# A change to a kernel

A Trainium2 kernel in raw Bass. Each change is traced through the code before it is run; then its result is given, and at the end why.

## The inputs

From the reference program:

~~~python
D_MODEL = 1024
BATCH = 1
SEQ = 512
DEPTH = 2
HG_HEADS = 4
HG_DIM = 128
HG_WIDTH = HG_HEADS * HG_DIM
HG_CHUNK = 64
NSA_HEADS = 8
NSA_KV_HEADS = 2
NSA_GROUP = NSA_HEADS // NSA_KV_HEADS
NSA_DIM = 64
NSA_WIDTH = NSA_HEADS * NSA_DIM
NSA_KV_WIDTH = NSA_KV_HEADS * NSA_DIM
CMP_LEN = 32
CMP_STRIDE = 16
CMP_HIDDEN = 256
SLC_LEN = 64
SLC_TOP = 16
SLC_QBLOCK = 32
WINDOW = 512
SWA_QBLOCK = 128
N_BRANCH = 3
MIX_WIDTH = HG_WIDTH + NSA_WIDTH
D_FF = ((8 * D_MODEL + 3 * 256 - 1) // (3 * 256)) * 256
ROPE_THETA = 10000.0
RMS_EPS = 1e-6
NEG = -1e30
FORCED_SCORE = 1e9
IN_SPLITS = (HG_WIDTH, HG_WIDTH, HG_WIDTH, HG_WIDTH, NSA_WIDTH,
             NSA_KV_WIDTH, NSA_KV_WIDTH, NSA_KV_WIDTH, NSA_KV_WIDTH, NSA_KV_WIDTH, NSA_KV_WIDTH,
             NSA_HEADS * N_BRANCH)
IN_WIDTH = sum(IN_SPLITS)
IN_SPLIT_POINTS = tuple(int(v) for v in np.cumsum(IN_SPLITS)[:-1])
DEPTH_2 = 1
HEAD_DIM = 64
FOX_HEADS = 8
FOX_WIDTH = FOX_HEADS * HEAD_DIM
DIFF_HEADS = 4
def setup_inputs(seed=0):
    out = dict(first_inputs(seed))
    for name, value in second_inputs(seed + 1).items():
        if name != "x":
            out[name + "_2"] = value
    return out
def setup_inputs(seed=0):
    import zlib
    import numpy as np
    out = dict(_drawn_inputs(seed))
    spreads = {}
    factors = {'hg_lb_logits': 5.621,
     'q_gain': 4.261,
     'k_gain': 4.115,
     'cmp_pe_k': 3.168,
     'g_mix_2': 3.455,
     'b_fgate_2': 4.58,
     'lambda_q2_2': 3.255,
     'lambda_k2_2': 8.0,
     'g_diff_sub_2': 7.875,
     'g_cross_2': 8.0,
     'g_mem_2': 8.0,
     'g_ffn_2': 2.915,
     'b_group_2': 8.0,
     'b_expert_2': 8.0,
     'g_final_2': 2.757}
    for name, (base, spread) in spreads.items():
        noise = np.random.default_rng([zlib.crc32(name.encode()), seed]).standard_normal(out[name].shape)
        drawn = base * np.exp(spread * noise) if base else spread * noise
        out[name] = __import__('jax').numpy.asarray(drawn.astype(out[name].dtype))
    for name, factor in factors.items():
        out[name] = (out[name] * factor).astype(out[name].dtype)
    return out
~~~

## The kernel

This version passes the check below. Parts that the changes do not touch are left out, as marked.

~~~python
from contextlib import ExitStack
import numpy as np
import concourse.bass as bass
from concourse import mybir
F32 = mybir.dt.float32
F32R = mybir.dt.float32r
BF16 = mybir.dt.bfloat16
I32 = mybir.dt.int32
ALU = mybir.AluOpType
ACT = mybir.ActivationFunctionType
AX = mybir.AxisListType
P = 128
T = 512
D = 1024
KO = D // P
QT = T // P
# ... lines 17 to 20 left out
FFC = FF // P
RING = 4
MEM = 256
NEXP = 32
TB = 64
# ... lines 26 to 36 left out
T_LAYER = 108
# ... lines 38 to 44 left out
M_MIX, M_MEM, M_CROSS, M_FFN, M_SUB, M_FREQ, M_BF, M_WF, M_LAM, M_WGE, M_BGE, M_IOTA, M_E, M_P, M_Q, M_END = (
    0, 8, 16, 24, 32, 33, 34, 35, 99, 355, 643, 679, 807, 839, 840, 848)
OVB = OVER + 1
NBLK = NEXP + OVB + 2
EMPTY = 8192.0
# ... lines 50 to 53 left out
EV = dict(
    tile=T_LAYER,
    whi=T_LAYER, split=T_LAYER,
# ... lines 57 to 70 left out
    silu=FFC, act=FFC, scaled=2 * FFC, sqadd=2,
# ... lines 72 to 74 left out
def build(nc, ring_w, xT_in, cols_in, misc_in, tabs_in, masks_in, par_in, sel_in, pos_in, memT_in, gfin_in,
          w_gate, w_up, w_down, hm_dram, y_dram, out):
    ctx = ExitStack()
    with ctx:
        def sb(name, shape, dt=F32):
            return ctx.enter_context(nc.sbuf_tensor(name, shape, dt))
        PS = ctx.enter_context(nc.psum_tensor("PS", [P, 8, 512], F32))
        xT = sb("xT", [P, KO, T])
        def aliased(dt, *shapes):
            with ExitStack() as scope:
                return [scope.enter_context(nc.sbuf_tensor(name, shape, dt)) for name, shape in shapes]
        xh, xl = aliased(F32R, ("xh", [P, KO, T]), ("xl", [P, KO, T]))
        xraw = sb("xraw", [P, 2 * KO * T])
        xn = xraw[:, 0:KO * T].rearrange("p (a b) -> p a b", b=T)
# ... lines 89 to 95 stand in the diff
        misc_all = sb("misc_all", [P, DEPTH, MISC])
        misc = sb("misc", [P, MISC])
        tabs_r, = aliased(F32R, ("tabs_r", [P, 2 * T]))
        tabs = sb("tabs", [P, 2 * T])
        mats = sb("mats", [P, 5 * P + 1])
        maskb = sb("maskb", [P, K_GRAM + 8 * P], BF16)
        eps = sb("eps", [P, 4])
        grp = eps[:, 2:4]
        sq2 = sb("sq2", [P, 2, T])
        lnb = sb("lnb", [P, T])
        cos, sin = tabs[:, 0:T], tabs[:, T:2 * T]
        ones_d, ones_h, ones_64, rotm, ident = (mats[:, i * P:i * P + P] for i in range(5))
# ... lines 108 to 152 left out
        weight = dict(G=(arena[:, 8192:12288], arena[:, 0:4096]), U=(arena[:, 12288:16384], arena[:, 4096:8192]),
                      D=(arena[:, 16384:20480], xraw[:, KO * T:]))
        yg = [at_(1024 * i, D) for i in range(2 * QT)]
        xtok = ring
        xflat = xT[:, :, :].rearrange("p a b -> p (a b)")
        xg = (xflat[:, 0:D], xflat[:, D:2 * D])
        ysb = (xflat[:, 2 * D:3 * D], xflat[:, 3 * D:4 * D])
        xgT = [xn[:, u, :].rearrange("p (a b) -> p a b", b=TB) for u in range(2)]
        turned = PS[:, 0:2, :].rearrange("p c (a b) -> p (c a) b", b=P)
        sil, hid_tok = xn[TB:P, 2, :], xn[TB:P, 3, :]
        hT = [xn[:, 4, 4 * TB * u:4 * TB * u + 4 * TB].rearrange("p (a b) -> p a b", b=TB) for u in range(2)]
        ftmp = sb("ftmp", [P, 2, T])
        ekb_r, = aliased(F32R, ("ekb_r", [P, 4, T]))
        ekb = sb("ekb", [P, 4, T])
        ebuf, kdb = ekb[:, 0:2, :], ekb[:, 2:4, :]
        ebl = sb("ebl", [P, 4, 4])
        gmask = maskb[:, K_GRAM:K_GRAM + 8 * P]
        one = sb("one", [P, 1])
# ... lines 171 to 176 stand in the diff
        hsb = (rrs[:, 0, :], rrs[:, 1, :])
        Pr = (rrs[:, 0, :], rrs[:, 1, :], lnb)
        PTs = (sq2[:, 0, :], sq2[:, 1, :])
        DB = ekb[:, :, :].rearrange("p (v a) (g s) -> p v a g s", a=2, g=2)
        hid = sb("hid", [P, 2, 2, 62])
        kcr = sb("kcr", [P, 32])
        nmx = sb("nmx", [P, 4, 4])
        Lt = sb("Lt", [P, 2, 24])
        Rc = sb("Rc", [P, 24])
        gates = sb("gates", [P, QT, 24])
# ... lines 187 to 198 left out
        v_ch = ctx.enter_context(nc.semaphore("v_ch"))
        g_ch = ctx.enter_context(nc.semaphore("g_ch"))
        NIN = 4
        par = misc_all[:, :, :].rearrange("p a b -> p (a b)")
# ... lines 203 to 213 left out
        lg = tabs[:, 0:144].rearrange("p (q e) -> p q e", e=36)
        em, oh1, oh2, rnk, tmpe = (tabs[:, 144 + 128 * i:272 + 128 * i].rearrange("p (q e) -> p q e", e=NEXP)
                                   for i in range(5))
        rt = tabs[:, 784:1024]
        pos = sb("pos", [P, 2, QT])
        wts = sb("wts", [P, 2, QT])
        slot8 = sb("slot8", [P, 3, 2 * QT])
        idxi = sb("idxi", [P, 2], I32)
        idyi = sb("idyi", [P, 2], I32)
        hidf = hid[:, :, :, :].rearrange("p a b c -> p (a b c)")
        hid_i = hidf.bitcast(I32).unsqueeze(2)
        tabx, taby = hid_i[0:TB, 0:NBLK, :], hid_i[0:TB, NBLK:2 * NBLK, :]
        ovi = sb("ovi", [P, 24], I32)
        Ab = hidf[:, 2 * NBLK + TB:2 * NBLK + 2 * TB].bitcast(BF16).rearrange("p (q e) -> p q e", e=NEXP)
        sq2b = sq2[:, :, :].rearrange("p a b -> p (a b)").bitcast(BF16)
        rankoh = sq2b[:, 0:8 * TB].rearrange("p (j s) -> p j s", s=TB)
        blkoh = sq2b[:, 8 * TB:8 * TB + 24 * NBLK].rearrange("p (j c b) -> p j c b", c=3, b=NBLK)
        reach = ftmp[:, 0, 0:8 * (NBLK + 1)].rearrange("p (j b) -> p j b", b=NBLK + 1)
# ... lines 232 to 243 stand in the diff
        def dma_of(i, u):
            v = (i + u // 2) * 16 + 16
            return max(v, 0) if isinstance(v, int) else v
        def blocks(eng, body, first, end):
            body(first // 2, 0, False, True)
            body(first // 2, 1, True, True)
            with eng.Fori(first // 2 + 1, end // 2 - 1) as i:
# ... lines 251 to 258 left out
        def nsa_items():
            items = []
            for qt in range(QT):
                q = slice(qt * P, qt * P + P)
                cmp, full = [], ([], [])
                for g in range(2):
                    half = slice(64 * g, 64 * g + 64)
# ... lines 266 to 291 left out
        def causal_item(kind, qt, q, kk, pv, L, extra=()):
# ... lines 293 to 295 left out
        def block2_items():
            items = []
            for qt in range(QT):
                qs, n = slice(qt * P, qt * P + P), P * (qt + 1)
                this = []
                for h in range(8):
                    half = slice(64 * (h % 2), 64 * (h % 2) + 64)
# ... lines 303 to 306 left out
                for i in range(4):
                    for c in range(2):
                        half = slice(64 * c, 64 * c + 64)
# ... lines 310 to 324 left out
        def cross_items(k0, t0):
            items = []
            for qt in range(QT):
                this = []
                for h in range(4):
                    half = slice(64 * (h % 2), 64 * (h % 2) + 64)
# ... lines 331 to 385 left out
        def _(sp):
            sp.dma_start(xT[:, :, :], xT_in.rearrange("c p t -> p c t")).then_inc(s_in, 16)
            sp.dma_start(mats[:, :], tabs_in[:, 2 * T:2 * T + 5 * P + 1]).then_inc(s_in, 16)
            sp.dma_start(cols[:, :, :], cols_in).then_inc(s_in, 16)
            sp.dma_start(misc_all[:, :, :], misc_in).then_inc(s_in, 16)
            def load_tiles(first, end):
                with sp.Fori(first // RING, end // RING) as i:
                    for s in range(RING):
                        sp.wait_ge(sems["tile"], i * RING + (s + 1))
                        sp.dma_start(ring[:, s, :], ring_w[i * RING + s]).then_inc(slot[s], 16)
            load_tiles(0, RING)
            sp.dma_start(tabs[:, :], tabs_in[:, 0:2 * T]).then_inc(s_tab, 16)
            sp.dma_start(maskb[:, :].bitcast(mybir.dt.uint16), masks_in).then_inc(s_tab, 16)
            load_tiles(RING, PARAMS2_AT)
            sp.dma_start(par[:, 0:M_END], par_in).then_inc(sems["b_in"], 16)
            sp.dma_start(gtmp[:, 0:T].bitcast(I32), pos_in).then_inc(sems["b_in"], 16)
# ... lines 402 to 429 stand in the diff
                    load_down(i, u - 1, i * 2 + (u - 1))
            load_down(NEXP // 2 - 1, 1, NEXP - 1)
            sp.wait_ge(MS["ro"], 1)
            with overflow(sp):
                ex = [sp.value_load(ovi[0:1, j:j + 1], min_val=0, max_val=NEXP - 1) for j in range(OVB)]
                i = NEXP // 2
                for j in range(OVB):
                    load_gu(i, j, ex[j])
                    if j:
                        load_down(i, j - 1, ex[j - 1])
                load_down(i, OVB - 1, ex[OVB - 1])
                sp.wait_ge(MS["yd"][(OVB - 2) % 2], dma_of(i, OVB - 2))
                sp.wait_ge(MS["yd"][(OVB - 1) % 2], dma_of(i, OVB - 1))
            sp.wait_ge(MS["yd"][0], dma_of(NEXP // 2 - 1, 0))
            sp.wait_ge(MS["yd"][1], dma_of(NEXP // 2 - 1, 1))
            for qt in range(QT):
                for k in range(2):
                    sp.dma_start(yg[2 * qt + k], y_dram[k, qt]).then_inc(MS["yg"][qt], 16)
            for qt in range(QT):
                sp.wait_ge(MS["ff"], qt + 1)
                sp.dma_start(out[qt], yg[2 * qt]).then_inc(s_out, 16)
            sp.wait_ge(s_out, 16 * QT)
        @block.gpsimd
        def _(pool):
            def split(base, t, second=None):
# ... lines 455 to 458 left out
                pool.sem_inc(g_ch, 1)
                nc.gpsimd.tensor_scalar(hi, ring[:, t % RING, :], 1.0, 0.0, ALU.mult, ALU.add
                                        ).then_inc(sems["whi"], 1)
                pool.wait_ge(sems["whi"], base + (t + 1))
                nc.gpsimd.tensor_tensor(wlo[:, t % RING, :], ring[:, t % RING, :], hi, ALU.subtract
                                        ).then_inc(sems["split"], 1)
            def unsplit(base, t):
                pool.wait_ge(slot[t % RING], base * (16 // RING) + 16 * (t // RING + 1))
                pool.wait_ge(sems["split"], base + t)
                pool.sem_inc(sems["whi"], 1)
                pool.sem_inc(sems["split"], 1)
# ... lines 470 to 504 left out
            with pool.Fori(0, (B_WO + 4 - B_GA) // 4) as j:
                for u in range(4):
                    split(j * 4 + DEPTH * T_LAYER, B_GA + u)
# ... lines 508 to 513 stand in the diff
                nc.gpsimd.tensor_copy(idxi[0:TB, u % 2:u % 2 + 1], tabx[:, i * 2 + u, :]).then_inc(MS["gx"], 1)
                pool.wait_ge(MS["gx"], lin(i, u, 1, 1))
                pool.sem_inc(MS["go"], 1)
                pool.indirect_dma_start(xg[u % 2][0:TB, :], None, hm_dram, bass.IndirectOffsetOnAxis(
                    ap=idxi[0:TB, u % 2:u % 2 + 1], axis=0), bounds_check=T - 1, oob_is_err=False
                    ).then_inc(MS["xg"][u % 2], 16)
            def scatter(i, u, last=False):
                if last:
                    pool.wait_ge(MS["yd"][u % 2], dma_of(i, u - 2))
# ... lines 523 to 525 left out
                pool.sem_inc(MS["go"], 1)
                nc.gpsimd.tensor_copy(idyi[0:TB, u % 2:u % 2 + 1], taby[:, i * 2 + u, :]).then_inc(MS["gy"], 1)
                pool.wait_ge(MS["gy"], lin(i, u, 1, 1))
                if last:
                    pool.wait_ge(MS["yea"], lin(i, u, 1, 1))
                    pool.wait_ge(MS["yev"], lin(i, u, 1, 1))
                pool.sem_inc(MS["go"], 1)
                pool.indirect_dma_start(y_dram.rearrange("k q p d -> (k q p) d"), bass.IndirectOffsetOnAxis(
                    ap=idyi[0:TB, u % 2:u % 2 + 1], axis=0), ysb[u % 2][0:TB, :], None, bounds_check=2 * T - 1, oob_is_err=False
# ... lines 535 to 542 stand in the diff
                    scatter(i, u - 1)
            blocks(pool, moe_g, 0, NEXP)
            scatter(NEXP // 2 - 1, 1, True)
            pool.wait_ge(MS["yd"][0], dma_of(NEXP // 2 - 1, 0))
            pool.wait_ge(MS["yd"][1], dma_of(NEXP // 2 - 1, 1))
            with overflow(pool):
                blocks(pool, moe_g, NEXP, NEXP + OVB)
                scatter((NEXP + OVB) // 2 - 1, 1, True)
                pool.wait_ge(MS["yd"][0], dma_of((NEXP + OVB) // 2 - 1, 0))
                pool.wait_ge(MS["yd"][1], dma_of((NEXP + OVB) // 2 - 1, 1))
        @block.scalar
        def _(act_e):
# ... lines 555 to 559 left out
            def norm_rstd(l, n, hn, m, mem=False):
# ... lines 561 to 576 left out
                nc.scalar.activation(rstd[:, 0:w], lnb[:, 0:w], ACT.Exp, scale=-0.5).then_inc(sems["rstd"], 1)
# ... lines 578 to 581 left out
            def late_norm(l):
# ... lines 583 to 589 left out
                nc.scalar.activation(lnb[:, :], PS[:, 4, :], ACT.Ln, bias=eps[:, 0:1]).then_inc(a_ch, 1)
                act_e.wait_ge(a_ch, a_step())
                nc.scalar.activation(rstd[:, :], lnb[:, :], ACT.Exp, scale=-0.5).then_inc(sems["rstd"], 1)
# ... lines 593 to 624 left out
            def step(l, kind, i):
# ... lines 626 to 632 left out
                elif kind == "gate_h":
                    ln_exp_tables()
                    act_e.wait_ge(sems["f"], nth("f", l, i + 1))
                    nc.scalar.activation(ftmp[:, i % 2, :], ftmp[:, i % 2, :], ACT.Ln).then_inc(sems["ln"], 1)
                elif kind == "scan":
# ... lines 638 to 642 left out
                    nc.scalar.activation(kdb[:, i % 2, :], kdb[:, i % 2, :], ACT.Exp).then_inc(sems["kqexp"], 1)
# ... lines 644 to 740 left out
                            nc.scalar.activation(sq2[:, u, :], ftmp[:, u, :], ACT.Silu).then_inc(sems["silu"], 1)
# ... lines 742 to 744 left out
            def step2(kind, i):
# ... lines 746 to 771 left out
                elif kind == "flog":
# ... lines 773 to 776 left out
                    nc.scalar.activation(qg[0:8, 0, :], lnb[0:8, :], ACT.Abs).then_inc(a_ch, 1)
                    act_e.wait_ge(a_ch, a_step())
                    nc.scalar.activation(qg[0:8, 0, :], qg[0:8, 0, :], ACT.Exp, scale=-1.0).then_inc(a_ch, 1)
# ... lines 780 to 810 left out
            def attend(l, items):
                ln_exp_tables()
                for s in range(len(items) + 5):
# ... lines 814 to 835 left out
                    if "t3" in it:
                        act_e.wait_ge(sems["tr"], nth("tr", l, it["t3"] + 1))
# ... lines 838 to 861 left out
            act_e.wait_ge(sems["b_in"], 48)
            for kind, i in STEPS2:
                step2(kind, i)
# ... lines 865 to 871 stand in the diff
                nc.scalar.activation(dst, PS[:, 4 + g % 4, :], ACT.Identity).then_inc(MS["te"], 1)
                if g < 8 and half:
                    act_e.wait_ge(MS["te"], g + 1)
# ... lines 875 to 884 stand in the diff
                nc.scalar.activation(xgT[u % 2], turned[:, :, 0:TB], ACT.Identity).then_inc(MS["xea"], 1)
            def silu(i, u):
                act_e.wait_ge(MS["gm"], lin(i, u, 2, 2))
                act_e.wait_ge(MS["hm"], lin(i, u, 1, 0))
                nc.scalar.activation(sil, PS[0:TB, 2, :], ACT.Silu).then_inc(MS["sl"], 1)
            def y_a(i, u, bank=5):
                act_e.wait_ge(MS["useD"], lin(i, u, 2, 2))
# ... lines 892 to 899 stand in the diff
            blocks(act_e, moe_a, 0, NEXP)
            y_a(NEXP // 2 - 1, 1, 2)
            with overflow(act_e):
# ... lines 903 to 906 left out
            for qt in range(QT):
                act_e.wait_ge(MS["fa"], qt + 1)
                nc.scalar.activation(yg[2 * qt + 1], yg[2 * qt], ACT.Square, accum_out=small[:, qt:qt + 1]
# ... lines 910 to 917 left out
        def _(v):
            ch = {"base": 0, "n": 0}
            def v_step():
                ch["n"] += 1
                return ch["base"] + ch["n"]
            def low_parts(l, m):
                for c in range(KO):
                    v.wait_ge(sems["xh"], nth("xh", l, 8 * m + c + 1))
                    nc.vector.tensor_tensor(xl[:, c, :], xr[:, c, :], xh[:, c, :], ALU.subtract
                                            ).then_inc(sems["xn"], 1)
# ... lines 928 to 934 left out
            def step(l, kind, i):
# ... lines 936 to 987 left out
                elif kind == "gram":
# ... lines 989 to 995 left out
                    nc.vector.tensor_reduce(AT[:, i, :], gtmp[:, :].rearrange("p (l t) -> p t l", t=P),
                                            AX.X, ALU.add).then_inc(sems["at"], 1)
                    v.wait_ge(sems["at"], nth("at", l, i + 1))
# ... lines 999 to 1109 left out
                            v.wait_ge(sems["silu"], l * FFC + j * 2 + (u + 1))
# ... lines 1111 to 1292 left out
                                                   ).then_inc(sems["xn"], 1)
# ... lines 1294 to 1306 left out
            def nsa_combine(l, last):
                qt, part = last
                b, bank = ((1, 5), (0, 7), (2, 6))[part]
# ... lines 1310 to 1335 left out
            def attend(l, items, combine):
                for s in range(len(items) + LAG_V):
# ... lines 1338 to 1345 left out
                                v.wait_ge(sems["tr"], nth("tr", l, it["t3"] + 1))
# ... lines 1347 to 1365 left out
                    if it:
                        t = it["t"]
                        v.wait_ge(sems["tr"], nth("tr", l, t + 1))
# ... lines 1369 to 1432 left out
            v.sem_inc(sems["tile"], RING)
            v.sem_inc(sems["evac"], 2)
            v.sem_inc(sems["rrstd"], 1)
            v.sem_inc(sems["rope"], 1)
            v.sem_inc(sems["h"], 8)
            v.sem_inc(sems["act"], 2)
# ... lines 1439 to 1451 left out
            small_parts(par[:, M_WF:M_WF + 64], 64)
            for kind, i in STEPS2:
                step2(kind, i)
            tt, ts, red = nc.vector.tensor_tensor, nc.vector.tensor_scalar, nc.vector.tensor_reduce
            E_ = par[:, M_E:M_E + NEXP]
            def over(x, shape):
                return (x.unsqueeze(2) if x.shape[1] == shape[0] and shape[0] != shape[1] else x.unsqueeze(1)
                        ).broadcast_to([P, *shape])
            gm, gs, prm, v1, v2, dd = (rt[:, 16 + 4 * j:20 + 4 * j] for j in (0, 2, 3, 4, 5, 1))
            e1 = dd
# ... lines 1462 to 1467 stand in the diff
            v.wait_ge(v_ch, v_step())
            red(gm, g4, AX.X, ALU.max).then_inc(v_ch, 1)
            v.wait_ge(v_ch, v_step())
            ge = rt[:, 0:16].rearrange("p (q g) -> p q g", g=4)
            tt(ge, g4, gm.unsqueeze(2).broadcast_to([P, 4, 4]), ALU.subtract).then_inc(MS["rq"], 1)
            goh = tmpe[:, 0, 0:16].rearrange("p (q g) -> p q g", g=4)
            pri = tmpe[:, 0, 16:32].rearrange("p (q g) -> p q g", g=4)
            ts(desc, E_, -1.0, 32.0, ALU.mult, ALU.add).then_inc(v_ch, 1)
            v.wait_ge(v_ch, v_step())
            tt(pri, g4, gm.unsqueeze(2).broadcast_to([P, 4, 4]), ALU.is_equal).then_inc(v_ch, 1)
            v.wait_ge(v_ch, v_step())
            tt(pri, pri, desc[:, 0:4].unsqueeze(1).broadcast_to([P, 4, 4]), ALU.mult).then_inc(v_ch, 1)
            v.wait_ge(v_ch, v_step())
            red(prm, pri, AX.X, ALU.max).then_inc(v_ch, 1)
            v.wait_ge(v_ch, v_step())
            tt(goh, pri, prm.unsqueeze(2).broadcast_to([P, 4, 4]), ALU.is_equal).then_inc(v_ch, 1)
            v.wait_ge(v_ch, v_step())
            ts(goh, goh, -1.0, 1e30, ALU.add, ALU.mult).then_inc(v_ch, 1)
# ... lines 1486 to 1495 left out
            def first_best(vmax, oh):
                red(vmax, em[:, :, :], AX.X, ALU.max).then_inc(v_ch, 1)
                v.wait_ge(v_ch, v_step())
                tt(tmpe[:, :, :], em[:, :, :], bc(vmax), ALU.is_equal).then_inc(v_ch, 1)
                v.wait_ge(v_ch, v_step())
                tt(tmpe[:, :, :], tmpe[:, :, :], row(desc), ALU.mult).then_inc(v_ch, 1)
                v.wait_ge(v_ch, v_step())
                red(prm, tmpe[:, :, :], AX.X, ALU.max).then_inc(v_ch, 1)
                v.wait_ge(v_ch, v_step())
                tt(oh[:, :, :], tmpe[:, :, :], bc(prm), ALU.is_equal).then_inc(v_ch, 1)
                v.wait_ge(v_ch, v_step())
            first_best(v1, oh1)
            nc.vector.scalar_tensor_tensor(out=em[:, :, :], in0=oh1[:, :, :], scalar=-2e30, in1=em[:, :, :],
                                                 op0=ALU.mult, op1=ALU.add).then_inc(v_ch, 1)
            v.wait_ge(v_ch, v_step())
# ... lines 1511 to 1529 stand in the diff
            v.wait_ge(v_ch, v_step())
            ts(ovc, cnt, 1.0 / TB, -0.5 / TB, ALU.mult, ALU.add).then_inc(v_ch, 1)
            v.wait_ge(v_ch, v_step())
            more = gtmp[:, 0:7 * NEXP].rearrange("p (e j) -> p e j", j=7)
            tt(more, ovc.unsqueeze(2).broadcast_to([P, NEXP, 7]), E_[:, 1:8].unsqueeze(1).broadcast_to([P, NEXP, 7]),
               ALU.is_ge).then_inc(v_ch, 1)
            v.wait_ge(v_ch, v_step())
            red(ovc, more, AX.X, ALU.add).then_inc(v_ch, 1)
# ... lines 1538 to 1542 left out
            tt(ovs, incl, ovc, ALU.subtract).then_inc(v_ch, 1)
            v.wait_ge(v_ch, v_step())
            tt(addr, ovs, E_, ALU.subtract).then_inc(v_ch, 1)
            v.wait_ge(v_ch, v_step())
            ts(addr, addr, float(NEXP - 1), float(TB), ALU.add, ALU.mult).then_inc(v_ch, 1)
            v.wait_ge(v_ch, v_step())
            ts(tmpe[:, :, :], ps_rank, float(TB) - 0.5, None, ALU.is_ge).then_inc(v_ch, 1)
            v.wait_ge(v_ch, v_step())
            tt(tmpe[:, :, :], tmpe[:, :, :], row(addr), ALU.mult).then_inc(v_ch, 1)
            v.wait_ge(v_ch, v_step())
            tt(rnk[:, :, :], tmpe[:, :, :], ps_rank, ALU.add).then_inc(v_ch, 1)
            v.wait_ge(v_ch, v_step())
            ts(addr, E_, float(TB), None, ALU.mult).then_inc(v_ch, 1)
            v.wait_ge(v_ch, v_step())
            tt(rnk[:, :, :], rnk[:, :, :], row(addr), ALU.add).then_inc(v_ch, 1)
            v.wait_ge(v_ch, v_step())
            for k, oh in enumerate((oh1, oh2)):
                tt(tmpe[:, :, :], rnk[:, :, :], oh[:, :, :], ALU.mult).then_inc(v_ch, 1)
                v.wait_ge(v_ch, v_step())
                red(pos[:, k, :], tmpe[:, :, :], AX.X, ALU.add).then_inc(v_ch, 1)
# ... lines 1563 to 1566 left out
            ts(quot, pos8, 1.0 / TB, None, ALU.mult).then_inc(v_ch, 1)
            v.wait_ge(v_ch, v_step())
            tt(reach[:, :, :], quot.unsqueeze(2).broadcast_to([P, 8, NBLK + 1]),
               iota[:, 0:NBLK + 1].unsqueeze(1).broadcast_to([P, 8, NBLK + 1]), ALU.is_ge).then_inc(v_ch, 1)
            v.wait_ge(v_ch, v_step())
            red(blkno, reach[:, :, 1:], AX.X, ALU.add).then_inc(v_ch, 1)
            v.wait_ge(v_ch, v_step())
            nc.vector.scalar_tensor_tensor(out=rank8, in0=blkno, scalar=-float(TB), in1=pos8,
                                           op0=ALU.mult, op1=ALU.add).then_inc(v_ch, 1)
            v.wait_ge(v_ch, v_step())
            tt(inblk[:, :, :], reach[:, :, 0:NBLK], reach[:, :, 1:], ALU.subtract).then_inc(v_ch, 1)
            v.wait_ge(v_ch, v_step())
            for j in range(8):
                ts(rankoh[:, j, :], iota[:, 0:TB], rank8[:, j:j + 1], None, ALU.is_equal)
            nc.vector.tensor_copy(blkoh[:, :, 0, :], inblk[:, :, :])
# ... lines 1582 to 1587 stand in the diff
            def er(x):
                return x.unsqueeze(1).broadcast_to([P, 16, NEXP])
            tt(j8, jj, er(ovs), ALU.is_ge).then_inc(v_ch, 1)
            v.wait_ge(v_ch, v_step())
            tt(j8b, jj, er(incl), ALU.is_lt).then_inc(v_ch, 1)
            v.wait_ge(v_ch, v_step())
            tt(j8, j8, j8b, ALU.mult).then_inc(v_ch, 1)
            v.wait_ge(v_ch, v_step())
            tt(j8, j8, er(E_), ALU.mult).then_inc(v_ch, 1)
            v.wait_ge(v_ch, v_step())
            red(small[:, 0:16], j8, AX.X, ALU.add).then_inc(v_ch, 1)
            v.wait_ge(v_ch, v_step())
# ... lines 1600 to 1621 stand in the diff
                tt(hid_tok, sil, PS[TB:P, 3, :], ALU.mult).then_inc(MS["hm"], 1)
            def hidden_turned(i, u):
                v.wait_ge(MS["th"], lin(i, u, 1, 1))
                v.wait_ge(MS["useD"], lin(i, u, 2, -2))
                nc.vector.tensor_copy(hT[u % 2], PS[:, 4, 0:4 * TB].rearrange("p (a b) -> p a b", b=TB)
                                      ).then_inc(MS["hc"], 1)
            def y_v(i, u, bank=6):
                v.wait_ge(MS["useD"], lin(i, u, 2, 2))
                v.wait_ge(MS["yd"][(u - 2) % 2], dma_of(i, u - 2))
                nc.vector.tensor_copy(ysb[u % 2][0:TB, T:D], PS[TB:2 * TB, bank, :]).then_inc(MS["yev"], 1)
# ... lines 1632 to 1648 left out
            v.wait_ge(MS["te"], 16)
            v.wait_ge(MS["gf"], 16)
            for qt in range(QT):
                v.wait_ge(MS["yg"][qt], 32)
# ... lines 1653 to 1662 left out
        def _(pe):
            mm = nc.tensor.matmul
# ... lines 1665 to 1670 left out
            def feature_major(l, out, t, wait, wait_low=None):
# ... lines 1672 to 1680 left out
                for c in range(KO):
                    pe.wait_ge(sems["xn"], nth("xn", l, (wait if wait_low is None else wait_low) + c + 1))
# ... lines 1683 to 1692 left out
                        pe.wait_ge(sems["at"], nth("at", l, 16))
# ... lines 1694 to 1719 left out
                        pe.wait_ge(sems["at"], nth("at", l, i - 1))
# ... lines 1721 to 1898 left out
                            pe.wait_ge(sems["xn"], nth("xn", l, 8 + c + 1))
# ... lines 1900 to 1915 left out
                        pe.wait_ge(sems["xn"], nth("xn", l, 16))
# ... lines 1917 to 2010 left out
            def turn_mix(l, it):
# ... lines 2012 to 2015 left out
                ins.then_inc(sems["tr"], 1)
# ... lines 2017 to 2032 left out
            def attend(l, items):
                nb = banks(items)
                queue = [it for it in items if it and it["kind"] != "mix"]
                for s in range(len(items) + LAG_V):
# ... lines 2037 to 2047 left out
                    if it:
# ... lines 2049 to 2054 left out
                        else:
# ... lines 2056 to 2059 left out
                            ins.then_inc(sems["tr"], 1)
                    it = items[s - LAG_V] if 0 <= s - LAG_V < len(items) else None
                    if it and it["kind"] != "mix":
                        pe.wait_ge(sems["pt"], nth("pt", l, it["t"] + 1))
                        if it.get("first", 0):
                            pe.wait_ge(sems["ofree"], nth("ofree", l, it["first"]))
# ... lines 2066 to 2100 left out
                    step(l, kind, i)
            pe.wait_ge(sems["b_in"], 48)
            for kind, i in STEPS2:
                step2(kind, i)
# ... lines 2105 to 2119 stand in the diff
                src = xn if g < 8 else xT
                for c in range(4):
# ... lines 2122 to 2136 stand in the diff
            ins.then_inc(MS["tb"], 1)
            def turn_x(i, u):
                pe.wait_ge(MS["xg"][u % 2], dma_of(i, u))
                pe.wait_ge(MS["xea"], lin(i, u, 1, 0))
                for c in range(KO):
                    ins = nc.tensor.transpose(PS[:, c // 4, (c % 4) * P:(c % 4) * P + P],
                                              xg[u % 2][:, c * P:c * P + P], ident)
                ins.then_inc(MS["xt"], 1)
            def gate_up(i, u):
                pe.wait_ge(MS["xea"], lin(i, u, 1, 1))
                pe.wait_ge(MS["hm"], lin(i, u, 1, 0))
                for h in range(2):
                    pe.wait_ge(MS["wG"][2 * (u % 2) + h], (i + u // 2) * 16 + 16)
                    pe.wait_ge(MS["wU"][2 * (u % 2) + h], (i + u // 2) * 16 + 16)
# ... lines 2151 to 2156 left out
            def turn_h(i, u):
                pe.wait_ge(MS["hm"], lin(i, u, 1, 1))
                pe.wait_ge(MS["hc"], lin(i, u, 1, 0))
                for c in range(4):
                    ins = mm(PS[:, 4, c * TB:c * TB + TB], hid_tok[:, c * P:c * P + P], ident[TB:P, TB:P],
                             start=True, stop=True)
                ins.then_inc(MS["th"], 1)
            def down(i, u, quarters=range(4), bank=5):
                pe.wait_ge(MS["hc"], lin(i, u, 1, 1))
# ... lines 2166 to 2184 stand in the diff
                    down(i, u - 1, range(2))
# ... lines 2186 to 2192 stand in the diff
                pe.wait_ge(MS["yea"], lin(NEXP // 2 - 1, 1, 1, 1))
                pe.wait_ge(MS["yev"], lin(NEXP // 2 - 1, 1, 1, 1))
                blocks(pe, moe_p, NEXP, NEXP + OVB)
# ... lines 2196 to 2235 left out
def ring_tiles(a):
    out = np.zeros((NTILES, P, 1024), np.float32)
    for l in range(DEPTH):
# ... lines 2239 to 2258 left out
        first = a["w_out"][l][0:4 * P].reshape(4, P, 4, 2, P)
# ... lines 2260 to 2328 left out
def constants():
    half = 32
# ... lines 2331 to 2352 left out
    for qt in range(QT):
# ... lines 2354 to 2363 left out
def kernel(**inputs):
# ... lines 2365 to 2387 left out
    hm_dram = nc.dram_tensor("hm_dram", (T, D), F32, kind="Internal").ap()
# ... lines 2389 to 2393 left out
~~~

## The check

Each version is built for the chip and then run in the instruction-level simulator with its race detector on. The run must end, and the outputs must be finite and agree with the reference within bounds. A version can fail by a data race, a semaphore race, a deadlock, NaN or inf, wrong values, a read of memory that it has not written, or a refusal by the build. The simulator fills memory that was never written with NaN and refuses most reads of bytes that still belong to an earlier tile.

## Change 1, to the kernel above

~~~diff
--- before.py
+++ after.py
@@ -89,7 +89,8 @@
         xr = xraw[:, KO * T:].rearrange("p (a b) -> p a b", b=T)
         wlo, = aliased(F32R, ("wlo", [P, RING, 1024]))
         ring = sb("ring", [P, RING, 1024])
-        whi = sb("whi", [P, 2, 1024], F32R)
+        whi, = aliased(F32R, ("whi", [P, 2, 1024]))
+        whi_f = sb("whi_f", [P, 2, 1024])
         wsm = sb("wsm", [P, 2, 7 * 24 + P], F32R)
         cols = sb("cols", [P, DEPTH, NCOL])
         lcol = sb("lcol", [P, NCOL])
@@ -171,6 +172,7 @@
         gtmp = sb("gtmp", [P, 8 * P])
         xs, = aliased(F32R, ("xs", [P, 2, 2, T]))
         qgn = sb("qgn", [P, 4, T])
+        first_down = (whi_f[:, :, :].rearrange("p a b -> p (a b)"), qgn[:, :, :].rearrange("p a b -> p (a b)"))
         qg, qnb = qgn[:, 0:2, :], qgn[:, 2:4, :]
         rrs = sb("rrs", [P, 2, T])
         rstd = rrs[:, 0, :]
@@ -232,12 +234,12 @@
         inblk = ftmp[:, 1, 0:8 * NBLK].rearrange("p (j b) -> p j b", b=NBLK)
         hsilu = ftmp[:, 0, :]
         MS = {k: ctx.enter_context(nc.semaphore("m_" + k)) for k in (
-            "go", "gx", "gy", "lgT", "lgs", "tr", "te", "hd", "lg", "rq", "rp", "A", "rk", "ro", "oh",
+            "go", "gx", "gy", "lgT", "lgs", "lgv", "tr", "te", "hd", "lg", "rq", "rp", "A", "rk", "ro", "oh",
             "tb", "ti", "xt", "xea", "sl", "hm", "th", "hc", "yea", "yev", "gf", "fa", "fs",
             "ff",
             "gm", "useD")}
         MS.update({k: [ctx.enter_context(nc.semaphore(f"m_{k}{u}")) for u in range(n)]
-                   for k, n in (("xg", 2), ("wG", 4), ("wU", 4), ("wD", 4), ("yd", 2), ("yg", QT))})
+                   for k, n in (("xg", 2), ("wG", 4), ("wU", 4), ("wD", 4), ("wS", 2), ("yd", 2), ("yg", QT))})
         def lin(i, u, mult=1, c=0):
             v = i * (2 * mult) + (u * mult + c)
             return max(v, 0) if isinstance(v, int) else v
@@ -402,28 +404,32 @@
             sp.dma_start(memn[:, :, :], memT_in).then_inc(sems["b_in"], 16)
             load_tiles(PARAMS2_AT, NTILES)
             sp.wait_ge(sems["xs"], nth("xs", DEPTH, 8))
-            def load(w, i, u, e, h):
-                if not (isinstance(i, int) and i == 0):
+            def load(w, i, u, e, h, free=False):
+                if not free:
                     sp.wait_ge(MS["useD" if w == "D" else "gm"], lin(i, u, 2, h - 3))
                 half = slice(2048 * h, 2048 * h + 2048)
                 src = {"G": w_gate, "U": w_up, "D": w_down}[w][e]
                 sp.dma_start(weight[w][u % 2][:, half], src[:, half]).then_inc(MS["w" + w][2 * (u % 2) + h], 16)
-            def load_gu(i, u, e):
+            def load_gu(i, u, e, free=False):
                 for h in range(2):
-                    load("G", i, u, e, h)
-                    load("U", i, u, e, h)
-            def load_down(i, u, e):
+                    load("G", i, u, e, h, free)
+                    load("U", i, u, e, h, free)
+            def load_down(i, u, e, free=False):
                 for h in range(2):
-                    load("D", i, u, e, h)
-            load_gu(0, 0, 0)
-            load_down(0, 0, 0)
+                    load("D", i, u, e, h, free)
+            def load_first_down(h):
+                sp.dma_start(first_down[h], w_down[0][:, 2048 * h:2048 * h + 2048]).then_inc(MS["wS"][h], 16)
+            load_gu(0, 0, 0, True)
+            load_down(1, 0, 2, True)
             sp.wait_ge(sems["xs"], nth("xs", DEPTH, 10))
-            load_down(0, 1, 1)
+            load_down(0, 1, 1, True)
             sp.wait_ge(sems["xn"], nth("xn", DEPTH, 25))
-            load_gu(0, 1, 1)
+            load_gu(0, 1, 1, True)
+            load_first_down(0)
+            sp.wait_ge(MS["hd"], 16 * QT)
+            load_first_down(1)
             load_gu(1, 0, 2)
             load_gu(1, 1, 3)
-            load_down(1, 0, 2)
             with sp.Fori(2, NEXP // 2) as i:
                 for u in range(2):
                     load_gu(i, u, i * 2 + u)
@@ -508,6 +514,10 @@
             with pool.Fori(0, 2) as j:
                 for u in range(4):
                     split(j * 4 + DEPTH * T_LAYER, B_WO + 4 + u, whi_last if u == 3 else None)
+            def first_gather(u):
+                pool.sem_inc(MS["gx"], 1)
+                pool.indirect_dma_start(xg[u][0:TB, :], None, hm_dram, bass.IndirectOffsetOnAxis(
+                    ap=tabx[:, u, :], axis=0), bounds_check=T - 1, oob_is_err=False).then_inc(MS["xg"][u], 16)
             def gather(i, u):
                 pool.wait_ge(MS["xt"], lin(i, u, 1, -1))
                 pool.sem_inc(MS["go"], 1)
@@ -535,8 +545,8 @@
                     ).then_inc(MS["yd"][u % 2], 16)
             pool.wait_ge(MS["hd"], 16 * QT)
             pool.wait_ge(MS["ti"], 1)
-            gather(0, 0)
-            gather(0, 1)
+            first_gather(0)
+            first_gather(1)
             def moe_g(i, u, prev, next_):
                 gather(i, u + 2)
                 if prev:
@@ -865,7 +875,14 @@
             act_e.wait_ge(sems["h"], nth("h", DEPTH, 16))
             act_e.wait_ge(MS["lgT"], 1)
             nc.scalar.activation(lnb[0:36, :], PS[0:36, 0, :], ACT.Identity).then_inc(MS["lgs"], 1)
+            def weight_exps():
+                act_e.wait_ge(MS["rq"], 1)
+                nc.scalar.activation(rt[:, 0:16], rt[:, 0:16], ACT.Exp).then_inc(MS["rp"], 1)
+                act_e.wait_ge(MS["rq"], 2)
+                nc.scalar.activation(rt[:, 20:24], rt[:, 20:24], ACT.Exp).then_inc(MS["rp"], 1)
             for g in range(16):
+                if g == 8:
+                    weight_exps()
                 act_e.wait_ge(MS["tr"], g + 1)
                 qt, half = g % 8 // 2, g % 2
                 dst = (hmt[qt] if g < 8 else xtok[:, qt, :])[:, half * T:half * T + T]
@@ -875,10 +892,6 @@
                     act_e.dma_start(hm_dram[qt * P:qt * P + P, :], hmt[qt]).then_inc(MS["hd"], 16)
             act_e.wait_ge(MS["hd"], 16 * QT)
             act_e.dma_start(gfin, gfin_in).then_inc(MS["gf"], 16)
-            act_e.wait_ge(MS["rq"], 1)
-            nc.scalar.activation(rt[:, 0:16], rt[:, 0:16], ACT.Exp).then_inc(MS["rp"], 1)
-            act_e.wait_ge(MS["rq"], 2)
-            nc.scalar.activation(rt[:, 20:24], rt[:, 20:24], ACT.Exp).then_inc(MS["rp"], 1)
             def xgt_a(i, u):
                 act_e.wait_ge(MS["xt"], lin(i, u, 1, 1))
                 act_e.wait_ge(MS["gm"], lin(i, u, 2, -2))
@@ -892,8 +905,8 @@
                 act_e.wait_ge(MS["yd"][(u - 2) % 2], dma_of(i, u - 2))
                 nc.scalar.activation(ysb[u % 2][0:TB, 0:T], PS[0:TB, bank, :], ACT.Identity).then_inc(MS["yea"], 1)
             def moe_a(i, u, prev, next_):
+                silu(i, u)
                 xgt_a(i, u + 1)
-                silu(i, u)
                 if prev:
                     y_a(i, u - 1)
             xgt_a(0, 0)
@@ -1462,6 +1475,8 @@
             desc = rt[:, 48:80]
             cnt, ovc, incl, ovs, addr = (rt[:, 80 + 32 * j:112 + 32 * j] for j in range(5))
             g4 = lg[:, :, 0:4]
+            v.wait_ge(MS["lgT"], 1)
+            nc.vector.tensor_copy(lnb[TB:TB + 36, :], PS[TB:TB + 36, 2, :]).then_inc(MS["lgv"], 1)
             v.wait_ge(MS["lg"], 1)
             tt(lg[:, :, :], PS[:, 1, 0:144].rearrange("p (q e) -> p q e", e=36),
                      over(par[:, M_BGE:M_BGE + 36], (QT, 36)), ALU.add).then_inc(v_ch, 1)
@@ -1511,19 +1526,6 @@
             first_best(v2, oh2)
             tt(Ab[:, :, :], oh1[:, :, :], oh2[:, :, :], ALU.add).then_inc(MS["A"], 1)
             tt(dd, v2, v1, ALU.subtract).then_inc(MS["rq"], 1)
-            v.wait_ge(MS["rp"], 2)
-            red(gs, ge, AX.X, ALU.add).then_inc(v_ch, 1)
-            v.wait_ge(v_ch, v_step())
-            nc.vector.reciprocal(gs, gs).then_inc(v_ch, 1)
-            v.wait_ge(v_ch, v_step())
-            ts(prm, e1, 1.0, None, ALU.add).then_inc(v_ch, 1)
-            v.wait_ge(v_ch, v_step())
-            nc.vector.reciprocal(prm, prm).then_inc(v_ch, 1)
-            v.wait_ge(v_ch, v_step())
-            tt(wts[:, 0, :], prm, gs, ALU.mult).then_inc(v_ch, 1)
-            v.wait_ge(v_ch, v_step())
-            tt(wts[:, 1, :], wts[:, 0, :], e1, ALU.mult).then_inc(v_ch, 1)
-            v.wait_ge(v_ch, v_step())
             v.wait_ge(MS["rk"], 1)
             ps_rank = PS[:, 1, 0:128].rearrange("p (q e) -> p q e", e=NEXP)
             nc.vector.tensor_copy(cnt, PS[:, 1, 128:160]).then_inc(v_ch, 1)
@@ -1582,6 +1584,22 @@
             ts(blkoh[:, :, 1, :], inblk[:, :, :], par[:, M_P:M_P + 1], None, ALU.mult)
             tt(blkoh[:, :, 2, :], inblk[:, :, :], par[:, M_Q:M_Q + 8].unsqueeze(2).broadcast_to([P, 8, NBLK]),
                ALU.mult).then_inc(MS["oh"], 1)
+            seen, at_p, at_q = (PS[0:TB, 7, NBLK * c:NBLK * c + NBLK] for c in range(3))
+            rowx, rowy = inblk[0:TB, 0, :], inblk[0:TB, 1, :]
+            v.wait_ge(MS["tb"], 1)
+            ts(rowx, seen, -EMPTY, EMPTY, ALU.mult, ALU.add).then_inc(v_ch, 1)
+            v.wait_ge(v_ch, v_step())
+            tt(rowx, rowx, at_p, ALU.add).then_inc(v_ch, 1)
+            v.wait_ge(v_ch, v_step())
+            nc.vector.scalar_tensor_tensor(out=rowx, in0=at_q, scalar=float(P), in1=rowx,
+                                           op0=ALU.mult, op1=ALU.add).then_inc(v_ch, 1)
+            v.wait_ge(v_ch, v_step())
+            nc.vector.tensor_copy(taby[:, :, 0], rowx)
+            ts(rowy, rowx, T - 0.5, -float(T), ALU.is_ge, ALU.mult).then_inc(v_ch, 1)
+            v.wait_ge(v_ch, v_step())
+            tt(rowy, rowx, rowy, ALU.add).then_inc(v_ch, 1)
+            v.wait_ge(v_ch, v_step())
+            nc.vector.tensor_copy(tabx[:, :, 0], rowy).then_inc(MS["ti"], 1)
             j8 = gtmp[:, 0:512].rearrange("p (j e) -> p j e", e=NEXP)
             j8b = gtmp[:, 512:1024].rearrange("p (j e) -> p j e", e=NEXP)
             jj = E_[:, 0:16].unsqueeze(2).broadcast_to([P, 16, NEXP])
@@ -1600,22 +1618,19 @@
             nc.vector.tensor_copy(ovi[:, 0:16], small[:, 0:16]).then_inc(v_ch, 1)
             v.wait_ge(v_ch, v_step())
             nc.vector.tensor_copy(ovi[:, 16:17], incl[:, 31:32]).then_inc(MS["ro"], 1)
-            seen, at_p, at_q = (PS[0:TB, 7, NBLK * c:NBLK * c + NBLK] for c in range(3))
-            rowx, rowy = inblk[0:TB, 0, :], inblk[0:TB, 1, :]
-            v.wait_ge(MS["tb"], 1)
-            ts(rowx, seen, -EMPTY, EMPTY, ALU.mult, ALU.add).then_inc(v_ch, 1)
-            v.wait_ge(v_ch, v_step())
-            tt(rowx, rowx, at_p, ALU.add).then_inc(v_ch, 1)
-            v.wait_ge(v_ch, v_step())
-            nc.vector.scalar_tensor_tensor(out=rowx, in0=at_q, scalar=float(P), in1=rowx,
-                                           op0=ALU.mult, op1=ALU.add).then_inc(v_ch, 1)
-            v.wait_ge(v_ch, v_step())
-            nc.vector.tensor_copy(taby[:, :, 0], rowx)
-            ts(rowy, rowx, T - 0.5, -float(T), ALU.is_ge, ALU.mult).then_inc(v_ch, 1)
-            v.wait_ge(v_ch, v_step())
-            tt(rowy, rowx, rowy, ALU.add).then_inc(v_ch, 1)
-            v.wait_ge(v_ch, v_step())
-            nc.vector.tensor_copy(tabx[:, :, 0], rowy).then_inc(MS["ti"], 1)
+            v.wait_ge(MS["rp"], 2)
+            red(gs, ge, AX.X, ALU.add).then_inc(v_ch, 1)
+            v.wait_ge(v_ch, v_step())
+            nc.vector.reciprocal(gs, gs).then_inc(v_ch, 1)
+            v.wait_ge(v_ch, v_step())
+            ts(prm, e1, 1.0, None, ALU.add).then_inc(v_ch, 1)
+            v.wait_ge(v_ch, v_step())
+            nc.vector.reciprocal(prm, prm).then_inc(v_ch, 1)
+            v.wait_ge(v_ch, v_step())
+            tt(wts[:, 0, :], prm, gs, ALU.mult).then_inc(v_ch, 1)
+            v.wait_ge(v_ch, v_step())
+            tt(wts[:, 1, :], wts[:, 0, :], e1, ALU.mult).then_inc(v_ch, 1)
+            v.wait_ge(v_ch, v_step())
             def hidden(i, u):
                 v.wait_ge(MS["sl"], lin(i, u, 1, 1))
                 v.wait_ge(MS["th"], lin(i, u, 1, 0))
@@ -2105,15 +2120,29 @@
             ones_b, before_b = maskb[:, K_ONES:K_ONES + P], maskb[:, K_BEFORE:K_BEFORE + P]
             for c in range(KO):
                 pe.wait_ge(sems["xn"], nth("xn", DEPTH, 24 + c + 1))
-                ins = mm(PS[0:36, 0, :], par[:, M_WGE + 36 * c:M_WGE + 36 * c + 36], xn[:, c, :],
-                         start=(c == 0), stop=(c == 7))
+                o = TB * (c % 2)
+                ins = mm(PS[o:o + 36, 2 * (c % 2), :], par[:, M_WGE + 36 * c:M_WGE + 36 * c + 36], xn[:, c, :],
+                         start=(c < 2), stop=(c >= 6))
             ins.then_inc(MS["lgT"], 1)
             pe.wait_ge(MS["lgs"], 1)
+            pe.wait_ge(MS["lgv"], 1)
             for qt in range(QT):
-                ins = nc.tensor.transpose(PS[:, 1, 36 * qt:36 * qt + 36], lnb[0:36, qt * P:qt * P + P],
-                                          ident[0:36, 0:36])
+                for o in (0, TB):
+                    ins = mm(PS[:, 1, 36 * qt:36 * qt + 36], lnb[o:o + 36, qt * P:qt * P + P], ident[o:o + 36, o:o + 36],
+                             start=(o == 0), stop=(o == TB))
             ins.then_inc(MS["lg"], 1)
+            def rank():
+                pe.wait_ge(MS["A"], 1)
+                for qt in range(QT):
+                    for q in range(qt):
+                        mm(PS[:, 1, 32 * qt:32 * qt + 32], ones_b, Ab[:, q, :], start=(q == 0), stop=False)
+                    mm(PS[:, 1, 32 * qt:32 * qt + 32], before_b, Ab[:, qt, :], start=(qt == 0), stop=True)
+                for q in range(QT):
+                    ins = mm(PS[:, 1, 128:160], ones_b, Ab[:, q, :], start=(q == 0), stop=(q == 3))
+                ins.then_inc(MS["rk"], 1)
             for g in range(16):
+                if g == 8:
+                    rank()
                 qt, half = g % 8 // 2, g % 2
                 if g >= 4:
                     pe.wait_ge(MS["te"], g - 3)
@@ -2122,15 +2151,8 @@
                     ins = nc.tensor.transpose(PS[:, 4 + g % 4, c * P:c * P + P],
                                               src[:, 4 * half + c, qt * P:qt * P + P], ident)
                 ins.then_inc(MS["tr"], 1)
-            pe.wait_ge(MS["A"], 1)
-            for qt in range(QT):
-                for q in range(qt):
-                    mm(PS[:, 1, 32 * qt:32 * qt + 32], ones_b, Ab[:, q, :], start=(q == 0), stop=False)
-                mm(PS[:, 1, 32 * qt:32 * qt + 32], before_b, Ab[:, qt, :], start=(qt == 0), stop=True)
-            for q in range(QT):
-                ins = mm(PS[:, 1, 128:160], ones_b, Ab[:, q, :], start=(q == 0), stop=(q == 3))
-            ins.then_inc(MS["rk"], 1)
             pe.wait_ge(MS["oh"], 1)
+            pe.wait_ge(MS["te"], 16)
             for j in range(8):
                 ins = mm(PS[0:TB, 7, 0:3 * NBLK], rankoh[:, j, :], blkoh[:, j, :, :].rearrange("p c b -> p (c b)"),
                          start=(j == 0), stop=(j == 7))
@@ -2166,19 +2188,24 @@
                 if bank == 5:
                     pe.wait_ge(MS["yea"], lin(i, u, 1, 0))
                     pe.wait_ge(MS["yev"], lin(i, u, 1, 0))
+                first = isinstance(i, int) and i == u == 0
                 for k in quarters:
-                    pe.wait_ge(MS["wD"][2 * (u % 2) + k // 2], (i + u // 2) * 16 + 16)
+                    if first:
+                        pe.wait_ge(MS["wS"][k // 2], 16)
+                    else:
+                        pe.wait_ge(MS["wD"][2 * (u % 2) + k // 2], (i + u // 2) * 16 + 16 * (u % 2))
+                    w = first_down[k // 2][:, 1024 * (k % 2):1024 * (k % 2) + 1024] if first else (
+                        weight["D"][u % 2][:, 1024 * k:1024 * k + 1024])
                     for j in range(2):
-                        ins = mm(PS[TB * j:TB * j + TB, bank + j, :], hT[u % 2][:, k, :],
-                                 weight["D"][u % 2][:, 1024 * k + T * j:1024 * k + T * j + T],
+                        ins = mm(PS[TB * j:TB * j + TB, bank + j, :], hT[u % 2][:, k, :], w[:, T * j:T * j + T],
                                  start=(k == 0), stop=(k == 3))
                     if k % 2:
                         ins.then_inc(MS["useD"], 1)
             def moe_p(i, u, prev, next_):
-                turn_x(i, u + 1)
                 if prev:
                     turn_h(i, u - 1)
                 gate_up(i, u)
+                turn_x(i, u + 1)
                 if prev and next_:
                     down(i, u - 1)
                 elif prev:
@@ -2186,7 +2213,6 @@
                     turn_h(i, u)
                     down(i, u - 1, range(2, 4))
                     down(i, u, bank=2)
-            pe.wait_ge(MS["te"], 16)
             turn_x(0, 0)
             blocks(pe, moe_p, 0, NEXP)
             with overflow(pe):
~~~

### Trace

1. Hunks in order.
- `whi` becomes an F32R alias under the new F32 tensor `whi_f`.
- `first_down` names `whi_f` and `qgn`, 2048 floats each.
- New semaphores are `lgv` and `wS` (2).
- sp: the D slot 0 load becomes tile (1,0), tile (0,0)'s D goes to `first_down`, and flag `free` replaces the `i == 0` test.
- pool: `first_gather` uses `tabx[:, u, :]` directly.
- act: `weight_exps` moves to g == 8, and `silu` goes before `xgt_a`.
- vector: a copy of bank 2 to `lnb[64:100]` is added. The weight arithmetic moves last and the `tabx`/`taby` block earlier.
- PE: logits split over banks 0 and 2, matmuls against `ident` replace the transposes, `rank()` goes at g == 8, `te` 16 waits earlier, `first` is added in `down`, and `turn_x` follows `gate_up`.

2. Alias and size. `whi` was [P,2,1024] F32R, 8 KiB per partition. `aliased` leaves its scope, so `whi_f` takes the same 8 KiB. Growth is nil. `first_down[0]` holds 2048 floats, exactly the half `2048*h:2048*h+2048`, and `qgn` is 4*512 = 2048.

3. Is `whi` still read when `load_first_down(0)` lands? The sp queue waits `xn` 25 of DEPTH, the first normalised chunk. That norm needs every residual chunk, hence the last product that reads `whi`. The lines between are partly left out; the data flow closes it.

4. Is `qgn` free for `load_first_down(1)`? It waits `MS["hd"], 16 * QT`, so all four `hmt` stores have landed. `hmt` and `gfin` are defined in lines left out. `gfin` is filled after the same count, so an overlap with `qgn` would matter, but nothing printed shows one.

5. D counts by hand, with n = 2i+u.
- Slot 0: (1,0) is the first load, so `wD[0..1]` reach 16. `down(1,0)` waits 1*16+0 = 16, and (2,0) waits 32, its second load.
- Slot 1: (0,1) waits 16. With `down(i,-1)`, u//2 = -1 and u%2 = 1 give (i-1)*16+16; i = 1 gives 16, tile (0,1).
- Overflow i = 16, u = 2: 17*16, loads (1,0) to (17,0), which is 17 loads.
- The overwrite guard: load (2,0) waits `useD` 8+h-3 = 5+h. Tile n=2 raises it to 5 and 6. Load (1,1), from the loop as (2,-1), waits 3+h, which is tile 1's halves.
- `gm` for (1,0) is 1+h, tile 0's halves.

6. `first` is true only for Python ints i = u = 0, reached from `body(0, 1, ...)` as `down(0, 0)`. k = 0,1 wait `wS[0]` and k = 2,3 wait `wS[1]`. The slice 1024*(k%2)+T*j matches the old 1024*k+T*j inside each half.

7. `first_gather`. `tabx[:, u, :]` is a [64,1] int32 view, the same form as `idxi[0:TB, ...]`. Its writer is the vector copy carrying `MS["ti"]`, and pool waits `ti` 1. `gather(0,2)` waits `gx` lin = 3, which is two `sem_inc` and its own copy. `xg` overlays `xT`: `ti` follows `tb`, and `tb` follows the PE reads of `xT` in PE order.

8. Logits. c even writes PS[0:36, bank 0], c odd PS[64:100, bank 2]. `start=(c < 2)` opens each bank once. `lgT` sits on c = 7; the Trainium skill (TensorE) says matmuls complete in program order, so c = 6 has finished too. Are both halves summed? ACT copies bank 0 to `lnb[0:36]` with `lgs`, vector copies bank 2 to `lnb[64:100]` with `lgv`, and PE waits both. Out [128,36] adds o = 0 with start and o = 64 without. The next qt's start clears only the bits of finished columns, so the values stand.

9. Do the two matmuls meet in bank 1? o = 0 runs on rows 0..35 and o = 64 on rows 64..99: two row tiles writing the same bank and quadrants back to back. The Trainium skill's PSUM page says writes from different row tiles into one bank may not be simultaneous, and measured error 1004 at four or more columns. Here there are 36 columns and no wait between the two. This is a real hazard on silicon. The check is the instruction-level simulator, where both come from one PE queue and retire in order; whether its detector models row tiles is not shown. This stays open as the main risk.

10. Bank 2 reuse. `gate_up(0,0)` writes PS[0:64,2] long after PE waited `lgv`. `lnb` was last touched by ACT in `norm_rstd`, and `rstd` precedes `xn`. Closed.

11. `rank()` at g == 8. It waits `A`, which vector raises with no wait on `rp`. Bank 1 logits were read before `A`. ACT at g == 8 waits `rq` 1 and 2, both raised with no need of `te`. PE g = 8 waits `te` 5, already raised by the first half. No cycle. Bank 7 carries g = 3,7,11,15; the table product waits `te` 16 first.

12. Vector moves. `ge` is rt 0:16, dd 20:24, gs 24:28, prm 28:32; the block tables, `addr` and `ovs` use rt from 48. `j8` uses `gtmp` and `rowx` uses `inblk`. `quot`, `blkno` and `rank8` are defined in unseen lines; `slot8` [P,3,8] fits them. `prm` is rebuilt from `e1`. The wait on `rp` 2 goes with the block. `rowx` overwrites `inblk` after `tb`, when its `blkoh` readers are done.

13. MoE reorder, n = 0: PE `gate_up(0)` waits `xea` 1 (from `xgt_a(0,0)`), then `turn_x(1)`. ACT `silu(0)` waits `gm` 2, then `xgt_a(1)` waits `xt` 2 and `gm` 0. Middle n: `turn_h(n-1)` waits `hm` n, and `gate_up(n)` waits `xea` n+1, given by `xgt_a(n)` one trip earlier. `silu(n)` needs 2n+2, then `turn_x(n+1)` needs the gather issued at trip n-1, which waited `xt` n. No step waits on a later one. Last n = 31: `turn_x(32)` still runs and its gather was issued at trip 30. `turn_h(31)` waits `hm` 32, fed by `silu(31)`. `down(31, bank=2)` follows `hc` 32, so banks 2 and 3 are already read.

14. sp now waits `hd` before `load_gu(1,0)`. `hd` needs ACT g < 8 and PE transposes of `xn`, none of which needs those weights. No deadlock.

15. Numbers: logits are summed in two halves of four chunks, a rounding change only. A near tie in routing could flip, but that is unlikely.

16. Weighing: counts, buffer lifetimes and orders close. The riskiest new access is the row-tile pair on bank 1. In the simulator it is closed by PE program order and `start=(o == 0)`, with a bank conflict the most likely failure if row tiles are modelled. The unseen place of `gfin` against `qgn` comes second. The forecast is a pass.

Verdict before the run: it passes the check (chance of passing: 74 in 100).

### Result

The version failed with a data race.

~~~text
PsumBankConflict: PSUM bank conflict (core 0): PE WRITE(PS) and the earlier PE WRITE(PS) both use PSUM bank 1, partitions 0-31, and nothing orders them: the earlier instruction is PE instruction #8822 and engine PE is only synchronized with PE instructions through #8821. PSUM collision: two Tensor Engine matmuls from different row tiles (stationary operands at SBUF partitions 0 and 64, tiling mode 64x128) write the same PSUM bank quadrant (partitions 0-127 and 0-127) without ordering. The PE array runs different row tiles of one tiling mode concurrently; on trn2 this is NRT error 1004 (PSUM_COLLISION) at 4 or more fp32 columns per matmul and silently wrong sums at 1-2 columns.
Prior Instruction I-12968 :  PE Matmult wait:S[m_lgv]>=1 out=[dt.float32@PS_set+512:[[4096, 128], [1, 36]]] in=[dt.float32@mats_set+512:[[641, 36], [1, 36]], dt.float32@lnb_set:[[512, 36], [1, 128]]] start_tensor_calc=True stop_tensor_calc=False tile_size=(64, 128) tile_position=(0, 0) 
Current Instruction I-12969 :  PE Matmult out=[dt.float32@PS_set+512:[[4096, 128], [1, 36]]] in=[dt.float32@mats_set+41600:[[641, 36], [1, 36]], dt.float32@lnb_set+32768:[[512, 36], [1, 128]]] start_tensor_calc=False stop_tensor_calc=True tile_size=(64, 128) tile_position=(64, 0) 
~~~

## Trying a fix

Step 9 named this fault. I-12968 is the `o == 0` matmul (stationary at SBUF partition 0, tile_position (0, 0)) and I-12969 the `o == TB` one (partition 64, tile_position (64, 0)). Both write bank 1, and PE is synchronised only through #8821 while #8822 is unfinished. Queue order did not close it.

~~~diff
--- before.py
+++ after.py
@@ -2129,6 +2129,9 @@
             for qt in range(QT):
                 for o in (0, TB):
+                    pe.wait_ge(MS["lgT"], 2 * qt + o // TB + 1)
                     ins = mm(PS[:, 1, 36 * qt:36 * qt + 36], lnb[o:o + 36, qt * P:qt * P + P], ident[o:o + 36, o:o + 36],
                              start=(o == 0), stop=(o == TB))
+                    if qt < QT - 1 or o == 0:
+                        ins.then_inc(MS["lgT"], 1)
             ins.then_inc(MS["lg"], 1)
             def rank():
~~~

Every matmul of the eight now waits for its predecessor's completion, so `o == TB` to the next `qt`'s `o == 0` is ordered too. `lgT` is 1 after the logits, the waits run 1 to 8 and seven increments reach 8; the last matmul raises `lg`. The extra increments follow `lgs` and `lgv`, hence both readers' waits on 1. The main remaining risk is a later fault of this large change, in the reordered blocks or in `qgn`'s lifetime, hidden so far. Chance of passing: 72 in 100.

The patched version passed the check.

The pass confirms that ordering the row tiles removes the conflict, and that the reordered blocks and `qgn` bring no further failure in this check; no chip ran the patched version. The patch cures the fault and gives up any overlap among the eight matmuls. Its first wait, for `lgT` 1, adds nothing after `lgs` and `lgv`. "while #8822 is unfinished" reads too much into the message, which says only that nothing orders the pair.

## Why change 1 failed

The rule that decides is in the Trainium skill's PSUM page: matmuls from different row tiles may not write one PSUM bank at the same time, and software must order them. Before the change, every operand of the logits transposes started at partition 0, so they shared one row tile and queue order was enough.

A run on a chip would be at risk too: that page reports a measured error at this width. This kernel on a chip: not run.

The trace in hindsight. Step 9 had the pair, the bank, the 36 columns and the absent wait, then left it open, noting that "both come from one PE queue and retire in order" and that row tiles might not be modelled. Step 16 turned that into a closure: "In the simulator it is closed by PE program order and `start=(o == 0)`". The rule step 9 had just cited is an exception to reliance on queue order, so queue order could not answer it. `start` governs accumulation bits, not simultaneous access. The stated check fails a version on a data race, and the result files this bank conflict under that heading. The forecast should have been a failure.

Step 8 passed over the same pair, testing only sums and bits. Its "finished columns" also rested on queue order: one `qt`'s `o == TB` matmul and the next `qt`'s `o == 0` matmul are again two row tiles on bank 1, a pair that step 9 missed, so the bits could be cleared before the earlier columns were finished. Its split product, `PS[o:o + 36, 2 * (c % 2), :]`, is sound: the outputs differ in bank as well as in column tile, and `par` and `xn` start at partition 0. It stands unchanged in the patched version.

Step 4's open place, `gfin` against `qgn`, is not touched by the patch, and the patched version passed.

To carry over. When matmuls into one bank take operands that start at different partitions, in one accumulation or not, derive each matmul's row tile. Two row tiles of one tiling mode writing the same bank and quadrant need an order other than the PE queue. Otherwise give them separate banks, or operands that share one row tile.
